# Named counts for the constant-load and per-layer parameter-load waits in the fused mixer and PEER kernel

A Trainium2 kernel in raw Bass, reviewed for correctness before it was run.

## The reference

~~~python
import jax, jax.numpy as jnp
from jax import lax
import numpy as np
D_MODEL = 1024
BATCH = 1
SEQ = 128
DEPTH = 2
DEC_BATCH = 1
DEC_SEQ = 512
PAST_LEN = 128
GRID_W = 64
N_MOD = 6
EPS = 1e-6
N_HEADS = 8
N_KV_HEADS = 2
HEAD_DIM = 64
ATTN_W = N_HEADS * HEAD_DIM
KV_W = N_KV_HEADS * HEAD_DIM
Q_BLOCK = 128
ROPE_THETA = 10000.0
HY_CH = 256
HY_GROUPS = 4
HY_SHORT = 3
HY_BANDS = 16
HY_EMB = 1 + 2 * HY_BANDS
HY_FFN = 64
HY_FILTER_STD = 0.01
HY_DECAY_MIN = 3.07
HY_DECAY_MAX = 15.35
SG_W = 256
SG_GROUPS = 4
SG_GROUP_W = SG_W // SG_GROUPS
CHUNK = 128
MIX_W = ATTN_W + HY_CH + SG_W
Q_END = ATTN_W
K_END = Q_END + KV_W
V_END = K_END + KV_W
HY_END = V_END + 3 * HY_CH
IN_W = HY_END + 2 * SG_W
PEER_HEADS = 8
N_KEYS = 128
N_EXPERTS = N_KEYS * N_KEYS
PEER_KEY_DIM = 128
PEER_HALF = PEER_KEY_DIM // 2
PEER_TOPK = 16
TOKEN_BLOCK = 128
kernel_name = 'hyena_gmlp_gqa_peer_prefix_dit_step'
F32 = jnp.float32
def rmsnorm(x, g):
    xf = x.astype(F32)
    y = xf * lax.rsqrt(jnp.mean(xf * xf, axis=-1, keepdims=True) + EPS)
    return (y * g.astype(F32)).astype(x.dtype)
def rope_2d_tables(L):
    rows = L // GRID_W
    row = jnp.broadcast_to(jnp.arange(rows, dtype=F32)[:, None], (rows, GRID_W)).reshape(L)
    col = jnp.broadcast_to(jnp.arange(GRID_W, dtype=F32)[None, :], (rows, GRID_W)).reshape(L)
    n_axis = HEAD_DIM // 4
    inv = ROPE_THETA ** (-jnp.arange(n_axis, dtype=F32) / n_axis)
    ang = jnp.concatenate([row[:, None] * inv, col[:, None] * inv], axis=-1)
    return jnp.cos(ang), jnp.sin(ang)
def apply_rope(x, cos, sin):
    B, L, H, _ = x.shape
    xp = x.astype(F32).reshape(B, L, H, HEAD_DIM // 2, 2)
    a, b = xp[..., 0], xp[..., 1]
    c = cos[None, :, None, :]
    s = sin[None, :, None, :]
    out = jnp.stack([a * c - b * s, a * s + b * c], axis=-1).reshape(B, L, H, HEAD_DIM)
    return out.astype(x.dtype)
def attention(q, k, v):
    B, Lq, H, Dh = q.shape
    G = N_HEADS // N_KV_HEADS
    nb = Lq // Q_BLOCK
    qb = q.reshape(B, nb, Q_BLOCK, N_KV_HEADS, G, Dh).transpose(1, 0, 2, 3, 4, 5)
    scale = HEAD_DIM ** -0.5
    def block(qblk):
        s = jnp.einsum('bqkgd,bskd->bkgqs', qblk, k).astype(F32) * scale
        p = jax.nn.softmax(s, axis=-1).astype(v.dtype)
        return jnp.einsum('bkgqs,bskd->bqkgd', p, v)
    o = lax.map(block, qb)
    return o.transpose(1, 0, 2, 3, 4, 5).reshape(B, Lq, H * Dh)
def short_conv(z, w, b):
    zp = jnp.pad(z, ((0, 0), (1, 1), (0, 0)))
    return zp[:, :-2] * w[0] + zp[:, 1:-1] * w[1] + zp[:, 2:] * w[2] + b
def hyena_filter_fft(L, fw1, fb1, fr1, fw2, fb2, fr2, fw3, decay):
    t = jnp.arange(L, dtype=F32)
    tn = t / (L - 1)
    w = 2.0 * jnp.pi * t / L
    f = jnp.linspace(1e-4, HY_BANDS - 1, HY_BANDS, dtype=F32)
    zf = w[:, None] * f[None, :]
    feats = jnp.concatenate([tn[:, None], jnp.cos(zf), -jnp.sin(zf)], axis=-1)
    h = jnp.sin(fr1.astype(F32) * (feats @ fw1.astype(F32) + fb1.astype(F32)))
    h = jnp.sin(fr2.astype(F32) * (h @ fw2.astype(F32) + fb2.astype(F32)))
    h = (h @ fw3.astype(F32)).reshape(L, 2, HY_CH)
    h = h * jnp.exp(-tn[:, None, None] * jnp.abs(decay.astype(F32)))
    fwd, bwd = h[:, 0], h[:, 1]
    full = jnp.concatenate([fwd, jnp.zeros((1, HY_CH), F32), bwd[:0:-1]], axis=0)
    return jnp.fft.rfft(full, axis=0)
def hyena(z, P):
    B, L, _ = z.shape
    z = short_conv(z, P['hy_conv_w'], P['hy_conv_b'])
    x0, x1, v = jnp.split(z, 3, axis=-1)
    u = (x1 * v).astype(F32)
    Hf = hyena_filter_fft(L, P['hy_fw1'], P['hy_fb1'], P['hy_freq1'], P['hy_fw2'],
                          P['hy_fb2'], P['hy_freq2'], P['hy_fw3'], P['hy_decay'])
    U = jnp.fft.rfft(u, n=2 * L, axis=1)
    conv = jnp.fft.irfft(U * Hf[None], n=2 * L, axis=1)[:, :L]
    y = x0.astype(F32) * (conv + u * P['hy_skip'].astype(F32))
    return y.astype(z.dtype)
def chunk_gmlp(z, g, ws, bs):
    B, L, _ = z.shape
    u, v = jnp.split(jax.nn.gelu(z), 2, axis=-1)
    v = rmsnorm(v, g).reshape(B, L // CHUNK, CHUNK, SG_GROUPS, SG_GROUP_W)
    v = jnp.einsum('hpq,bnqhc->bnphc', ws, v) + bs.T[None, None, :, :, None]
    return u * v.reshape(B, L, SG_W)
def peer(h, wq, keys, u_tab, v_tab):
    B, L, D = h.shape
    T = B * L
    x = h.reshape(T, D)
    q = (x @ wq).reshape(T, PEER_HEADS, 2, PEER_HALF)
    s = jnp.einsum('thpd,hpnd->thpn', q, keys).astype(F32)
    s_top, i_top = lax.top_k(s, PEER_TOPK)
    cand = (s_top[:, :, 0, :, None] + s_top[:, :, 1, None, :]).reshape(T, PEER_HEADS, PEER_TOPK * PEER_TOPK)
    cidx = (i_top[:, :, 0, :, None] * N_KEYS + i_top[:, :, 1, None, :]).reshape(T, PEER_HEADS, PEER_TOPK * PEER_TOPK)
    sc, pos = lax.top_k(cand, PEER_TOPK)
    idx = jnp.take_along_axis(cidx, pos, axis=-1)
    gate = jax.nn.softmax(sc, axis=-1)
    nb = T // TOKEN_BLOCK
    E = PEER_HEADS * PEER_TOPK
    xb = x.reshape(nb, TOKEN_BLOCK, D)
    ib = idx.reshape(nb, TOKEN_BLOCK, E)
    gb = gate.reshape(nb, TOKEN_BLOCK, E).astype(x.dtype)
    def block(args):
        xt, it, gt = args
        ue = jnp.take(u_tab, it, axis=0)
        ve = jnp.take(v_tab, it, axis=0)
        a = jax.nn.gelu(jnp.einsum('td,ted->te', xt, ue))
        return jnp.einsum('te,ted->td', gt * a, ve)
    out = lax.map(block, (xb, ib, gb))
    return out.reshape(B, L, D)
def layer(x, mod, P, rope, k_ext, v_ext):
    B, L, _ = x.shape
    sh_m, sc_m, g_m, sh_f, sc_f, g_f = jnp.split(mod, N_MOD, axis=-1)
    h = rmsnorm(x, P['norm_mix_g']) * (1.0 + sc_m) + sh_m
    proj = h @ P['w_in']
    q = rmsnorm(proj[..., :Q_END].reshape(B, L, N_HEADS, HEAD_DIM), P['q_norm_g'])
    k = rmsnorm(proj[..., Q_END:K_END].reshape(B, L, N_KV_HEADS, HEAD_DIM), P['k_norm_g'])
    v = proj[..., K_END:V_END].reshape(B, L, N_KV_HEADS, HEAD_DIM)
    if rope is None:
        attn = attention(q, k, v)
    else:
        cos, sin = rope
        q_r = apply_rope(q, cos, sin)
        k_r = apply_rope(k, cos, sin)
        k_all = jnp.concatenate([k_ext.astype(k_r.dtype), k_r], axis=1)
        v_all = jnp.concatenate([v_ext.astype(v.dtype), v], axis=1)
        attn = attention(q_r, k_all, v_all)
    hy = hyena(proj[..., V_END:HY_END], P)
    sg = chunk_gmlp(proj[..., HY_END:], P['sg_norm_g'], P['sg_w'], P['sg_b'])
    mixed = jnp.concatenate([attn, hy.astype(attn.dtype), sg.astype(attn.dtype)], axis=-1) @ P['w_out']
    x = x + g_m * mixed
    h = rmsnorm(x, P['norm_ffn_g']) * (1.0 + sc_f) + sh_f
    x = x + g_f * peer(h, P['peer_wq'], P['peer_keys'], P['peer_u'], P['peer_v'])
    return x, k, v
def setup_inputs(seed: int = 0) -> dict:
    key = jax.random.key(seed)
    ks = iter(jax.random.split(key, 40))
    D = D_MODEL
    def nrm(shape, std):
        return std * jax.random.normal(next(ks), shape, jnp.float32)
    def gain(shape):
        return 1.0 + nrm(shape, 0.02)
    return {
        'x_prompt': nrm((BATCH, SEQ, D), 1.0),
        'x_sample': nrm((DEC_BATCH, DEC_SEQ, D), 1.0),
        'cache_k': nrm((DEC_BATCH, DEPTH, PAST_LEN, N_KV_HEADS, HEAD_DIM), 1.0),
        'cache_v': nrm((DEC_BATCH, DEPTH, PAST_LEN, N_KV_HEADS, HEAD_DIM), 1.0),
        'c': nrm((DEC_BATCH, D), 1.0),
        'c_ctx': nrm((D,), 1.0),
        'norm_mix_g': gain((DEPTH, D)),
        'norm_ffn_g': gain((DEPTH, D)),
        'ada_w': nrm((DEPTH, D, N_MOD * D), D ** -0.5),
        'ada_b': nrm((DEPTH, N_MOD * D), 0.01),
        'w_in': nrm((DEPTH, D, IN_W), D ** -0.5),
        'w_out': nrm((DEPTH, MIX_W, D), MIX_W ** -0.5),
        'q_norm_g': gain((DEPTH, HEAD_DIM)),
        'k_norm_g': gain((DEPTH, HEAD_DIM)),
        'hy_conv_w': nrm((DEPTH, HY_SHORT, 3 * HY_CH), HY_SHORT ** -0.5),
        'hy_conv_b': nrm((DEPTH, 3 * HY_CH), 0.01),
        'hy_fw1': nrm((DEPTH, HY_EMB, HY_FFN), HY_EMB ** -0.5),
        'hy_fb1': nrm((DEPTH, HY_FFN), 0.1),
        'hy_freq1': 1.0 + nrm((DEPTH, HY_FFN), 0.1),
        'hy_fw2': nrm((DEPTH, HY_FFN, HY_FFN), HY_FFN ** -0.5),
        'hy_fb2': nrm((DEPTH, HY_FFN), 0.1),
        'hy_freq2': 1.0 + nrm((DEPTH, HY_FFN), 0.1),
        'hy_fw3': nrm((DEPTH, HY_FFN, 2 * HY_CH), HY_FILTER_STD),
        'hy_decay': jax.random.uniform(next(ks), (DEPTH, 2, HY_CH), jnp.float32, HY_DECAY_MIN, HY_DECAY_MAX),
        'hy_skip': nrm((DEPTH, HY_CH), 1.0),
        'sg_norm_g': gain((DEPTH, SG_W)),
        'sg_w': nrm((DEPTH, SG_GROUPS, CHUNK, CHUNK), CHUNK ** -0.5),
        'sg_b': 1.0 + nrm((DEPTH, SG_GROUPS, CHUNK), 0.02),
        'peer_wq': nrm((DEPTH, D, PEER_HEADS * PEER_KEY_DIM), D ** -0.5),
        'peer_keys': nrm((DEPTH, PEER_HEADS, 2, N_KEYS, PEER_HALF), PEER_HALF ** -0.5),
        'peer_u': nrm((DEPTH, N_EXPERTS, D), D ** -0.5),
        'peer_v': nrm((DEPTH, N_EXPERTS, D), (PEER_HEADS * PEER_TOPK) ** -0.5),
    }
def reference(x_prompt, x_sample, cache_k, cache_v, c, c_ctx, norm_mix_g, norm_ffn_g, ada_w, ada_b,
              w_in, w_out, q_norm_g, k_norm_g, hy_conv_w, hy_conv_b, hy_fw1, hy_fb1, hy_freq1,
              hy_fw2, hy_fb2, hy_freq2, hy_fw3, hy_decay, hy_skip, sg_norm_g, sg_w, sg_b,
              peer_wq, peer_keys, peer_u, peer_v):
    rope = rope_2d_tables(x_sample.shape[1])
    y_p = x_prompt
    y_s = x_sample
    ks_ctx = []
    vs_ctx = []
    for l in range(DEPTH):
        P = {
            'norm_mix_g': norm_mix_g[l], 'norm_ffn_g': norm_ffn_g[l],
            'w_in': w_in[l], 'w_out': w_out[l],
            'q_norm_g': q_norm_g[l], 'k_norm_g': k_norm_g[l],
            'hy_conv_w': hy_conv_w[l], 'hy_conv_b': hy_conv_b[l],
            'hy_fw1': hy_fw1[l], 'hy_fb1': hy_fb1[l], 'hy_freq1': hy_freq1[l],
            'hy_fw2': hy_fw2[l], 'hy_fb2': hy_fb2[l], 'hy_freq2': hy_freq2[l],
            'hy_fw3': hy_fw3[l], 'hy_decay': hy_decay[l], 'hy_skip': hy_skip[l],
            'sg_norm_g': sg_norm_g[l], 'sg_w': sg_w[l], 'sg_b': sg_b[l],
            'peer_wq': peer_wq[l], 'peer_keys': peer_keys[l],
            'peer_u': peer_u[l], 'peer_v': peer_v[l],
        }
        mod_ctx = (jax.nn.silu(c_ctx)[None, :] @ ada_w[l] + ada_b[l])[:, None, :]
        mod_lat = (jax.nn.silu(c) @ ada_w[l] + ada_b[l])[:, None, :]
        y_p, k_l, v_l = layer(y_p, mod_ctx, P, None, None, None)
        ks_ctx.append(k_l)
        vs_ctx.append(v_l)
        y_s, _, _ = layer(y_s, mod_lat, P, rope, cache_k[:, l], cache_v[:, l])
    new_cache_k = jnp.stack(ks_ctx, axis=1)
    new_cache_v = jnp.stack(vs_ctx, axis=1)
    return (y_p, y_s, new_cache_k, new_cache_v)
_drawn_inputs = setup_inputs
def setup_inputs(seed=0):
    import zlib
    import numpy as np
    out = dict(_drawn_inputs(seed))
    spreads = {}
    factors = {'cache_k': 4.287,
     'cache_v': 3.649,
     'norm_ffn_g': 8.0,
     'q_norm_g': 8.0,
     'k_norm_g': 2.785,
     'hy_conv_b': 4.611,
     'hy_freq1': 3.485,
     'hy_freq2': 2.728,
     'sg_norm_g': 8.0,
     'sg_b': 8.0}
    for name, (base, spread) in spreads.items():
        noise = np.random.default_rng([zlib.crc32(name.encode()), seed]).standard_normal(out[name].shape)
        drawn = base * np.exp(spread * noise) if base else spread * noise
        out[name] = __import__('jax').numpy.asarray(drawn.astype(out[name].dtype))
    for name, factor in factors.items():
        out[name] = (out[name] * factor).astype(out[name].dtype)
    return out
~~~

## The kernel before

This version passed the check below.

Parts that the change does not touch are left out, as marked.

~~~python
from contextlib import ExitStack
import numpy as np
import concourse.bass as bass
from concourse import mybir
F32 = mybir.dt.float32
U32 = mybir.dt.uint32
ALU = mybir.AluOpType
ACT = mybir.ActivationFunctionType
AX = mybir.AxisListType
P = 128
D_MODEL = 1024
DEPTH = 2
LAT = 512
CTX = 128
TOK = LAT + CTX
PAST = 128
GRID_W = 64
EPS = 1e-6
HEAD_DIM = 64
ROPE_THETA = 10000.0
HY_CH = 256
HY_BANDS = 16
HY_EMB = 1 + 2 * HY_BANDS
HY_FFN = 64
SG_W = 256
PEER_HEADS = 8
N_KEYS = 128
TOPK = 16
N_EXPERTS = N_KEYS * N_KEYS
KC = D_MODEL // P
TILES = TOK // P
LAT_TILES = LAT // P
N_MOD_BLOCKS = 6 * D_MODEL // 512
BLOCK = 2048
SLOTS = 4
ROWS = 4
IDX_PLACES = 4
L_, C_ = 0, 1
WIDTH = (LAT, CTX)
COLS = (slice(0, LAT), slice(LAT, TOK))
NT = (LAT_TILES, 1)
TILE0 = (0, LAT_TILES)
S_GMIX = 0
S_GFFN = S_GMIX + KC
S_ADAB = S_GFFN + KC
S_QG = S_ADAB + 6 * KC
S_KG = S_QG + 1
S_CONVW = S_KG + 1
S_CONVB = S_CONVW + 18
S_FR1 = S_CONVB + 6
S_FB1 = S_FR1 + 1
S_FR2 = S_FB1 + 1
S_FB2 = S_FR2 + 1
S_SKIP = S_FB2 + 1
S_COLS = S_SKIP + 2
TWO_PI = 2.0 * np.pi
PI_HI = 6.28125
PI_MID = float(np.float32(TWO_PI - PI_HI))
PI_LO = float(np.float32(TWO_PI - PI_HI - PI_MID))
ROUND = 1.5 * 2.0 ** 23
SIN_MAX = 3.1415925
ATT_UNITS = tuple(8 * n for n in NT)
def attention_jobs(l, st):
    n_units = ATT_UNITS[st]
    jobs = [("fence", l, st, 0), ("as", l, st, 0), ("as", l, st, 1)]
    for n in range(n_units):
        jobs += [("as", l, st, n + 2)] if n + 2 < n_units else []
        jobs += [("at", l, st, n)] + ([("av", l, st, n - 1)] if n else [])
    return jobs + [("av", l, st, n_units - 1), ("fence", l, st, 1)]
def phase(l, st):
    return 2 * l + (st == L_)
def mixer_jobs(l, st):
    def js(text):
        out = []
        for word in text.split():
            kind, n = word.split(":")
            out.append((kind, l, st, int(n)))
        return out
    if st == C_:
        jobs = js("mod:0 mod:1 modT:0 mod:2 modT:1 mod:3 modT:2 mod:4 modT:3 rms:0 mod:5 modT:4 f1:0 mod:6 modT:5 f2:0 "
                  "mod:7 modT:6 f3:4 mod:8 modT:7 hf:4 mod:9 modT:8 mod:10 modT:9 mod:11 modT:10 modT:11")
        jobs += js("qk:0 vt:4 hs:0 hy:0 ko:0 hy:1 hy:2 hy:3 hy:4 hy:5 su:0 ut:0 su:1 qk:1 sp:0 hs:1 qk:2 hs:2 qk:3 sp:1 "
                   "hs:3 qk:4 df:4 hs:4 cv:0 cv:1")
    else:
        jobs = js("rms:0 f1:0 f2:0 f3:0 f3:1 f3:2 f3:3 hf:0 hf:1 hf:2 hf:3 "
                  "qk:0 vt:0 hs:0 vt:1 vt:2 rot:0 vt:3 hy:0 ck:0 hy:1 hy:2 hy:3 hy:4 hy:5 su:0 ut:0 su:1 ut:1 "
                  "qk:1 sp:0 hs:1 qk:2 rot:1 hs:2 qk:3 rot:2 hs:3 qk:4 rot:3 hs:4 sp:1 df:0 rot:4 df:1 df:2 df:3 cv:0 cv:1")
    jobs += attention_jobs(l, st)
    jobs += [("wo", l, st, j) for j in range(KC)] + [("rms", l, st, 1)] + [("wq", l, st, j) for j in range(KC)]
    jobs += [("tok", l, st, i) for i in range(2 * NT[st])]
    for i in range(2 * NT[st]):
        jobs += [("ka", l, st, i), ("kb", l, st, i)]
        jobs += start_jobs(phase(l, st)) if i == 1 and (st == L_ or l == 0) else []
    return jobs
ROOM = {"mod": 68, "modT": 8, "rms": 20, "f1": 10, "f2": 10, "f3": 10, "hf": 30, "qk": 48, "vt": 40, "hs": 5, "rot": 5,
        "ck": 2, "ko": 2, "hy": 38, "su": 53, "ut": 8, "sp": 5, "df": 12, "cv": 50, "as": 9, "at": 9, "av": 9, "wo": 53,
        "wq": 55, "tok": 6, "ka": 6, "kb": 6, "fence": 0, "stage": 0, "pick": 0, "gexp": 0}
GROUPS = ((0, C_), (0, L_), (1, C_), (1, L_))
UNITS = tuple(PEER_HEADS * NT[st] for _, st in GROUPS)
UNIT0 = tuple(sum(UNITS[:i]) for i in range(len(GROUPS)))
GROUP_TILE0 = tuple(u // PEER_HEADS for u in UNIT0)
PER_PIECE = 1
PIECES = TOPK // PER_PIECE
PICK_LINKS = (0, 5, 10, 16, 20, 23, 27)
PICK_PARTS = len(PICK_LINKS) - 1
# ... lines 106 to 130 left out
LOOP = "loop"
ORDER = mixer_jobs(0, C_)
# ... lines 133 to 154 left out
READ = {"rms": "stat_read", "mod": "modrow_ready", "modT": "mod_ready", "f1": "arg_ready", "f2": "arg_ready",
# ... lines 156 to 159 left out
BANKED = [j for j in ORDER if j[0] in READ]
BANK = {j: 2 + i % 6 for i, j in enumerate(BANKED)}
BANK_BEFORE = {j: BANKED[i - 6] for i, j in enumerate(BANKED) if i >= 6}
# ... lines 163 to 165 left out
STREAM = []
# ... lines 167 to 191 left out
AT = {block: n for n, (block, _) in enumerate(STREAM)}
def mixer_peer_kernel(nc, xT_in, cT_in, cache_k, cache_v, ada, win, wout, wq, dft, dft_ctx, small, wide, decays,
                      fw12, featsT, sgw, keysT, rope, consts, peer_u, peer_v,
                      y_prompt, y_sample, new_k, new_v):
    with ExitStack() as ctx:
        def sb(name, cols, dt=F32, parts=P):
            return ctx.enter_context(nc.sbuf_tensor(name, [parts, cols], dt))
        def sem(name):
            return ctx.enter_context(nc.semaphore(name))
# ... lines 201 to 274 left out
        SH_M, SC_M, G_M, SH_F, SC_F, G_F = range(0, 6 * KC, KC)
# ... lines 276 to 302 left out
        psum_cols = ctx.enter_context(nc.psum_tensor("psum", [P, 8 * 512], F32))
# ... lines 304 to 308 left out
        def row(table, k):
            return rows_ring[:, (table * ROWS + k % ROWS) * D_MODEL:(table * ROWS + k % ROWS + 1) * D_MODEL]
        names = """first_loaded const_loaded silu_ready zero_ready small_loaded cache_loaded cache_stored
        sq_ready sq_used stat_read rstd_ready xn_ready h_ready
        mod_mm modrow_ready modT_mm mod_ready scale_ready
# ... lines 314 to 342 left out
        KEYS = (PAST + LAT, CTX)
        HY_CHUNK = (2, 4, 3, 5, 0, 1)
# ... lines 345 to 353 left out
        TOPK_LINKS = PICK_LINKS[-1]
        STEPS_BEFORE_PLAIN = (10, *range(16, TOPK_LINKS + 1))
        block = ctx.enter_context(nc.Block())
        @block.sync
        def _(sp):
            for dst, src in ((csil, cT_in), (ident[:], consts[0])):
                sp.dma_start(dst, src).then_inc(s["first_loaded"], 16)
            def const_loads():
                for dst, src in ((xT, xT_in), (ones[:], consts[1]), (head_ones[:], consts[2]), (swap[:], consts[3]),
                                 (cos_sin, rope), (dft128, dft_ctx), (tok_const[:], consts[4][:, 0:TILES + 1 + TOPK])):
                    sp.dma_start(dst, src).then_inc(s["const_loaded"], 16)
            def small_loads(l):
                if l:
                    sp.wait_ge(s["kb_mm"], done("kb", l - 1, L_, 2 * LAT_TILES - 1))
                    sp.wait_ge(s["cv_ready"], done("cv", l - 1, L_, 1))
                for dst, src in ((par[:], small[l]), (widep[:], wide[l]), (decay, decays[l]),
                                 (fw12_place, fw12[l][:, 0:2 * HY_FFN]), (fw3, fw12[l][:, 2 * HY_FFN:]), (sgwT, sgw[l]),
                                 (feats[C_], featsT[:, LAT:TOK]), (feats[L_], featsT[:, 0:LAT])):
                    sp.dma_start(dst, src).then_inc(s["small_loaded"], 16)
                sp.dma_start(k_past[:], cache_k[l]).then_inc(s["cache_loaded"], 16)
                sp.dma_start(v_tok[:, TILES, :], cache_v[l]).then_inc(s["cache_loaded"], 16)
# ... lines 375 to 380 left out
                if n >= SLOTS:
                    name, value = STREAM[n - SLOTS][1]
                    sp.wait_ge(s[name], value)
                if kind == "keys":
                    sp.dma_start(slot(n)[:, 0:PEER_HEADS * N_KEYS], keysT[l]).then_inc(landed[n % SLOTS], 16)
                else:
                    src = dft[i] if kind in ("dft", "dftu") else {"ada": ada, "win": win, "wout": wout, "wq": wq}[kind][l][i]
                    sp.dma_start(slot(n), src).then_inc(landed[n % SLOTS], 16)
                if (kind, st, i) == ("wout", C_, 3):
                    sp.wait_ge(s["ko_ready"], l + 1)
                    sp.dma_start(new_k[l], k_out[:]).then_inc(s["cache_stored"], 16)
                    sp.wait_ge(s["vt_read"], done("vt", l, C_, LAT_TILES))
                    sp.dma_start(new_v[l], v_tok[:, LAT_TILES, :]).then_inc(s["cache_stored"], 16)
            sp.wait_ge(s["cache_stored"], 32 * DEPTH)
            for t in range(TILES):
                sp.wait_ge(s["y_copied"], t + 1)
                dst = y_sample[t * P:(t + 1) * P, :] if t < LAT_TILES else y_prompt
                sp.dma_start(dst, row(0, t % 2)).then_inc(y_stored[t % 2], 16)
            sp.wait_ge(y_stored[0], 16 * 3)
            sp.wait_ge(y_stored[1], 16 * 2)
        @block.gpsimd
        def _(pool):
            def fetch(table, grp, u, n, k):
                pool.wait_ge(s[("u_free", "v_free")[table]], (u + UNIT0[grp]) * TOPK + k + 1)
                pool.sem_inc(s["pool_tick"], 1)
                pool.indirect_dma_start(row(table, k), None, (peer_u, peer_v)[table],
                                        bass.IndirectOffsetOnAxis(ap=idx[n][:, k:k + 1], axis=0)
                                        ).then_inc(row_landed[table][k % ROWS], 16)
            def step(grp, u, n):
                known = isinstance(u, int)
                if not known or u < UNITS[grp]:
                    pool.wait_ge(s["idx_ready"], u + UNIT0[grp] + 1)
                for k in range(TOPK):
                    if not known or u < UNITS[grp]:
                        fetch(0, grp, u, n % IDX_PLACES, k)
                    if not known or u > 0:
                        fetch(1, grp, u - 1, (n - 1) % IDX_PLACES, k)
            pool.sem_inc(s["u_free"], ROWS)
            pool.sem_inc(s["v_free"], ROWS)
            for grp in range(len(GROUPS)):
                step(grp, 0, 0)
                with pool.Fori(0, UNITS[grp] // IDX_PLACES - 1) as four:
                    for n in range(1, IDX_PLACES + 1):
                        step(grp, four * IDX_PLACES + n, n)
                for u in range(UNITS[grp] - IDX_PLACES + 1, UNITS[grp] + 1):
                    step(grp, u, u)
            for table in range(2):
                for k in range(ROWS):
                    pool.wait_ge(row_landed[table][k], 16 * (TOPK // ROWS) * sum(UNITS))
        def row_value(g, k):
            return g * (16 * (TOPK // ROWS)) + 16 * (k // ROWS + 1)
        @block.tensor
        def _(pe):
            def blk(kind, l, st, i):
                n = AT[kind, l, st, i]
                pe.wait_ge(landed[n % SLOTS], 16 * (n // SLOTS + 1))
                return slot(n)
            def rms(l, st, i, g):
                first, w = KC * NUMBER["rms", l, st, i], WIDTH[st]
                if first == 0:
                    pe.wait_ge(s["const_loaded"], 16 * 7)
                for k in range(KC):
                    pe.wait_ge(s["sq_ready"], first + k + 1)
                    pe.matmul(g[:, 0:w], ones[:], sq[:, k % 2, 0:w], start=(k == 0), stop=(k == KC - 1)).then_inc(s["sq_used"], 1)
            def mod(l, st, n, g):
                for half in range(2):
                    w = blk("ada", l, st, 2 * n + half)
                    for j in range(4):
                        m = pe.matmul(g[0:2, 0:512], csil[:, 4 * half + j, :], w[:, j * 512:(j + 1) * 512],
                                      start=(half == 0 and j == 0), stop=(half == 1 and j == 3))
                m.then_inc(s["mod_mm"], 1)
            def modT(l, st, n, g):
                pe.wait_ge(s["modrow_ready"], done("mod", l, st, n))
                for j in range(4):
                    m = pe.transpose(g[:, 2 * j:2 * j + 2], mod_row[0:2, n % 2, j * P:(j + 1) * P], ident[0:2, 0:2])
                m.then_inc(s["modT_mm"], 1)
            def f1(l, st, n, g):
                pe.wait_ge(s["small_loaded"], 16 * 8 * (l + 1))
                pe.matmul(g[0:HY_FFN, 0:WIDTH[st]], fw1, feats[st], start=True, stop=True).then_inc(s["filt_mm"], 1)
            def f2(l, st, n, g):
                pe.wait_ge(s["sin_ready"], 2 * phase(l, st) + 1)
                pe.matmul(g[0:HY_FFN, 0:WIDTH[st]], fw2, sin_out[st][0:HY_FFN, 0, :], start=True, stop=True).then_inc(s["filt_mm"], 1)
            def f3(l, st, t, g):
                pe.wait_ge(s["sin_ready"], 2 * phase(l, st) + 2)
                pe.matmul(g, sin_out[st][0:HY_FFN, 1, (t - TILE0[st]) * P:(t - TILE0[st] + 1) * P], fw3, start=True, stop=True).then_inc(s["f3_mm"], 1)
            def spectrum(l, st, c, g, src, kind):
                for r in range(2):
                    out = g[:, r * HY_CH:(r + 1) * HY_CH]
                    if st == C_:
                        m = pe.matmul(out, dft128[:, r, :], src(0, r), start=True, stop=True)
                    else:
                        w = blk(kind, l, st, r)
                        for t in range(LAT_TILES):
                            m = pe.matmul(out, w[:, t * LAT + c * P:t * LAT + (c + 1) * P], src(t, r),
                                          start=(t == 0), stop=(t == LAT_TILES - 1))
                return m
            def hf(l, st, c, g):
                pe.wait_ge(s["ab_ready"], done("f3", l, st, TILE0[st] + NT[st] - 1))
                spectrum(l, st, c, g, lambda t, r: filt_ab[st][:, t, r, :], "dft").then_inc(s["hf_mm"], 1)
            def project(st, w, g, src, ready=None, first=0):
                for k in range(KC):
                    if ready:
                        pe.wait_ge(s[ready], first + k + 1)
                    m = pe.matmul(g[:, 0:WIDTH[st]], w[:, k * P:(k + 1) * P], src(k), start=(k == 0), stop=(k == KC - 1))
                return m
            def half_of(w, half):
                return w[:, half * 1024:(half + 1) * 1024]
            def from_h(st):
                return lambda k: hT[st][:, k, :]
            def from_mix(st):
                return lambda k: mix[:, k, COLS[st]]
            def qk(l, st, n, g):
                w = half_of(blk("win", l, st, 0), 0) if n == 0 else half_of(blk("win", l, st, 6 + (n - 1) // 2), (n - 1) % 2)
                project(st, w, g, from_h(st), "h_ready", KC * NUMBER["rms", l, st, 0]).then_inc(s["qk_mm"], 1)
            def vt(l, st, t, g):
                w0 = half_of(blk("win", l, st, 0), 1)
                w1 = blk("win", l, st, 1)
                a = (t - TILE0[st]) * P
                for k in range(KC):
                    x = hT[st][:, k, a:a + P]
                    pe.matmul(g[:, 0:P], x, w0[:, k * P:(k + 1) * P], start=(k == 0), stop=(k == KC - 1))
                for k in range(KC):
                    x = hT[st][:, k, a:a + P]
                    m = pe.matmul(g[:, P:3 * P], x, w1.rearrange("p (c k n) -> p c k n", c=2, k=KC)[:, :, k, :],
                                  start=(k == 0), stop=(k == KC - 1))
                m.then_inc(s["vt_mm"], 1)
            def hs(l, st, n, g):
                pe.wait_ge(s["hsq_ready"], done("qk", l, st, n))
                pe.matmul(g[:, 0:WIDTH[st]], head_ones[:], sq[:, n % 2, 0:WIDTH[st]], start=True, stop=True).then_inc(s["hs_mm"], 1)
            def rot(l, st, n, g):
                pe.wait_ge(s["qn_ready"], done("hs", l, st, n))
                pe.matmul(g, swap[:], qk_dst(st, n), start=True, stop=True).then_inc(s["rot_mm"], 1)
            def ck(l, st, n, g):
                pe.wait_ge(s["cache_loaded"], 32 * (l + 1))
                pe.transpose(g[:, 0:P], k_past[:], ident[:]).then_inc(s["ck_mm"], 1)
            def ko(l, st, n, g):
                pe.wait_ge(s["qn_ready"], done("hs", l, C_, 0))
                pe.transpose(g[:, 0:P], kT[C_], ident[:]).then_inc(s["ko_mm"], 1)
# ... lines 519 to 628 left out
                    for b in range(2):
                        m = pe.matmul(acc[:, b, :], zeros[:], cos_sin[:, 0, :], start=False, stop=True)
                    m.then_inc(s["acc_mm"], 1)
                    pe.wait_ge(s["acc_read"], latent_tile(grp, tile) + 1)
                else:
                    pe.wait_ge(s["v_free"], (tile + 1) * PEER_HEADS * TOPK + ROWS)
                for k in range(KC):
                    m = pe.transpose(acc[:, k // 4, k % 4 * P:k % 4 * P + P], out_chunk(GROUPS[grp][1], k), ident[:])
                m.then_inc(s["back_mm"], 1)
                pe.wait_ge(s["x_added"], tile + 1)
            mixers = {"rms": rms, "mod": mod, "modT": modT, "f1": f1, "f2": f2, "f3": f3, "hf": hf, "qk": qk, "vt": vt,
                      "hs": hs, "rot": rot, "ck": ck, "ko": ko, "hy": hy, "su": su, "ut": ut, "sp": sp_, "df": df, "cv": cv,
                      "wo": wo, "wq": wq_, "tok": tok, "ka": lambda *a: key(*a, 0), "kb": lambda *a: key(*a, 1)}
            unbanked = {"fence": fence, "as": att_scores, "at": att_transpose, "av": att_values}
            pe.wait_ge(s["first_loaded"], 32)
            pe.wait_ge(s["silu_ready"], 1)
            pe.wait_ge(s["zero_ready"], 1)
            for job in ORDER:
                kind, a, b, n = job
                if kind in mixers:
                    before = BANK_BEFORE.get(job)
                    if before:
                        pe.wait_ge(s[READ[before[0]]], read_value(before))
                    mixers[kind](a, b, n, psum[:, BANK[job], :])
                elif kind in unbanked:
                    unbanked[kind](a, b, n)
                elif kind == "open":
                    if GROUPS[a][1] == L_:
                        open_tile(a, tile_of(a, b))
                elif kind == "add":
                    if GROUPS[a][1] == L_:
                        add(a, UNIT0[a] + b, n)
                elif kind == "close":
                    close_tile(a, tile_of(a, b))
                elif kind == LOOP:
                    with pe.Fori(b, n) as t:
                        for kind, u, m, p in loop_steps(a, t):
                            if kind == "open":
                                open_tile(a, t + GROUP_TILE0[a])
                            elif kind == "add":
                                add(a, u + UNIT0[a], p)
                            elif kind == "close":
                                close_tile(a, t + GROUP_TILE0[a])
            for t in range(TILES):
                if t >= 4:
                    pe.wait_ge(s["y_copied"], t - 3)
                for k in range(KC):
                    m = pe.transpose(psum[:, 2 * (t % 4) + k // 4, k % 4 * P:k % 4 * P + P], xT[:, k, t * P:(t + 1) * P], ident[:])
                m.then_inc(s["y_mm"], 1)
        @block.scalar
        def _(act):
            n_link = [0]
            def link(ins):
                n_link[0] += 1
                ins.then_inc(s["act_link"], 1)
                act.wait_ge(s["act_link"], n_link[0])
            def rms(l, st, i, g):
                q, w = NUMBER["rms", l, st, i], WIDTH[st]
                first = KC * q
                if first == 0:
                    act.wait_ge(s["const_loaded"], 16 * 7)
                if i == 0 and l:
                    act.wait_ge(s["x_added"], GROUP_TILE0[phase(l - 1, st)] + NT[st])
                for k in range(KC):
                    if i:
                        act.wait_ge(s["x_ready"], done("wo", l, st, k))
                    if first + k >= 2:
                        act.wait_ge(s["sq_used"], first + k - 1)
                    act.activation(sq[:, k % 2, 0:w], xT[:, k, COLS[st]], ACT.Square).then_inc(s["sq_ready"], 1)
                act.wait_ge(s["sq_used"], first + KC)
                act.activation(rstd[:, 0:w], g[:, 0:w], ACT.Ln, bias=eps).then_inc(s["stat_read"], 1)
                act.wait_ge(s["stat_read"], q + 1)
                act.activation(rstd[:, 0:w], rstd[:, 0:w], ACT.Exp, scale=-0.5).then_inc(s["rstd_ready"], 1)
                shift, scale = ((SH_M, SC_M), (SH_F, SC_F))[i]
                act.wait_ge(s["scale_ready"], 2 * l + i + 1)
                for k in range(KC):
                    act.wait_ge(s["xn_ready"], first + k + 1)
                    act.activation(hT[st][:, k, :], hT[st][:, k, :], ACT.Identity, bias=modTs[l % 2][:, shift + k, st:st + 1],
                                   scale=modTs[l % 2][:, scale + k, st:st + 1]).then_inc(s["h_ready"], 1)
            def mod(l, st, n, g):
                q = NUMBER["mod", l, st, n]
                act.wait_ge(s["mod_mm"], q + 1)
                if q >= 2:
                    act.wait_ge(s["modT_mm"], q - 1)
                act.copy(mod_row[0:2, n % 2, :], g[0:2, :]).then_inc(s["modrow_ready"], 1)
            def sine(l, st, i):
                act.wait_ge(s["arg_ready"], 2 * phase(l, st) + i + 1)
                act.activation(sin_out[st][0:HY_FFN, i, :], sin_arg[st][0:HY_FFN, 0, :], ACT.Sin).then_inc(s["sin_ready"], 1)
            def f3(l, st, t, g):
                q = NUMBER["f3", l, st, t]
                if st == C_:
                    act.wait_ge(s["small_loaded"], 16 * 8 * (l + 1))
                    link(act.activation(decay, decay, ACT.Abs))
                if q >= 2:
                    act.wait_ge(s["ab_ready"], q - 1)
                act.activation(tmp[:, q % 2, :], decay, ACT.Exp, scale=neg_time[:, t:t + 1]).then_inc(s["env_ready"], 1)
            def hf(l, st, c, g):
                act.wait_ge(s["hf_mm"], done("hf", l, st, c))
                act.copy(filt[st][:, c - TILE0[st], :, :].rearrange("p r n -> p (r n)"), g).then_inc(s["filt_ready"], 1)
            def qk(l, st, n, g):
                act.wait_ge(s["qk_mm"], done("qk", l, st, n))
                if n >= 2:
                    act.wait_ge(s["hs_mm"], done("hs", l, st, n - 2))
                act.activation(sq[:, n % 2, 0:WIDTH[st]], g[:, 0:WIDTH[st]], ACT.Square).then_inc(s["hsq_ready"], 1)
            def hs(l, st, n, g):
                w = WIDTH[st]
                act.wait_ge(s["hs_mm"], done("hs", l, st, n))
                if n >= 2:
                    act.wait_ge(s["qn_ready"], done("hs", l, st, n - 2))
                act.activation(tmp[:, n % 2, 0:w], g[:, 0:w], ACT.Ln, bias=eps).then_inc(s["hs_read"], 1)
                act.wait_ge(s["hs_read"], done("hs", l, st, n))
                act.activation(tmp[:, n % 2, 0:w], tmp[:, n % 2, 0:w], ACT.Exp, scale=-0.5).then_inc(s["hr_ready"], 1)
            def vt(l, st, t, g):
                act.wait_ge(s["vt_mm"], done("vt", l, st, t))
                if st == C_ and l:
                    act.wait_ge(s["cache_stored"], 32 * l)
                act.copy(v_tok[:, t, :], g[:, 0:P])
                act.activation(sg_v[:, t, :], g[:, P:P + SG_W], ACT.Gelu_apprx_tanh).then_inc(s["vt_read"], 1)
                if t == TILE0[st] + NT[st] - 1:
                    act.wait_ge(s["vt_read"], done("vt", l, st, t))
                    a, b = TILE0[st], TILE0[st] + NT[st]
                    for i in range(a, b):
                        link(act.activation(sg_junk[:], sg_v[:, i, :], ACT.Square, accum_out=ssq[:, i:i + 1]))
                    link(act.activation(sg_rstd[:, a:b], ssq[:, a:b], ACT.Ln, bias=eps, scale=1.0 / SG_W))
                    act.activation(sg_rstd[:, a:b], sg_rstd[:, a:b], ACT.Exp, scale=-0.5).then_inc(s["sgr_ready"], 1)
            def ko(l, st, n, g):
                act.wait_ge(s["ko_mm"], l + 1)
                act.copy(k_out[:], g[:, 0:P]).then_inc(s["ko_ready"], 1)
            def hy(l, st, i, g):
                ph, w = phase(l, st), WIDTH[st]
                act.wait_ge(s["hy_mm"], done("hy", l, st, i))
                if i == 0:
                    act.wait_ge(s["pads_ready"], ph + 1)
                if i >= 2:
                    act.wait_ge(s["hy_conv"], 6 * ph + i - 1)
                if i == 2:
                    act.wait_ge(s["gu_ready"], 2 * ph + 1)
                cc = HY_CHUNK[i]
                act.copy(raw[st][:, i % 2, 1:1 + w], g[:, 0:w])
                act.activation(hy_dst(st, i), g[:, 0:w], ACT.Identity, bias=par[:, S_CONVB + cc:S_CONVB + cc + 1],
                               scale=par[:, S_CONVW + 6 + cc:S_CONVW + 6 + cc + 1]).then_inc(s["hy_read"], 1)
            def su(l, st, j, g):
                act.wait_ge(s["su_mm"], done("su", l, st, j))
                act.activation(mix[:, 6 + j, COLS[st]], g[:, 0:WIDTH[st]], ACT.Gelu_apprx_tanh).then_inc(s["su_ready"], 1)
            def ut(l, st, n, g):
                act.wait_ge(s["ut_mm"], done("ut", l, st, n))
                act.wait_ge(s["hy_conv"], 6 * phase(l, st) + 6)
                k = min(2, NT[st])
                act.copy(uT[st][:, 2 * n:2 * n + k, :].rearrange("p t n -> p (t n)"), g[:, 0:k * HY_CH]).then_inc(s["ut_ready"], 1)
            def wq_(l, st, j, g):
                act.wait_ge(s["wq_mm"], done("wq", l, st, j))
                act.copy(mix[:, j, COLS[st]], g[:, 0:WIDTH[st]]).then_inc(s["pq_ready"], 1)
# ... lines 781 to 812 left out
                if p == 0:
                    act.wait_ge(s["w_ready"], g + 1)
                for k in range(PER_PIECE * p, PER_PIECE * (p + 1)):
                    act.wait_ge(s["v_free"], g * TOPK + ROWS + k - 3)
                    act.activation(diag[:, k % 4, :], ident[:], ACT.Copy, scale=wts[:, k:k + 1]).then_inc(s["diag_ready"], 1)
            def close_tile(grp, tile):
                act.wait_ge(s["acc_mm"], latent_tile(grp, tile) + 1)
                act.copy(out_tok[L_], acc).then_inc(s["acc_read"], 1)
            act.wait_ge(s["first_loaded"], 32)
            act.activation(csil, csil, ACT.Silu).then_inc(s["silu_ready"], 1)
            for job in ORDER:
                kind, a, b, n = job
                if kind in jobs:
                    jobs[kind](a, b, n, psum[:, BANK[job], :])
                elif kind == "as":
                    if n < 2:
                        att_exp(a, b, n)
                elif kind == "at":
                    att_copy(a, b, n)
                    if n + 2 < ATT_UNITS[b]:
                        att_exp(a, b, n + 2)
                elif kind == "stage":
                    stage(a, b)
                elif kind == "gexp":
                    gexp(a, b)
                elif kind == "weigh":
                    weigh(UNIT0[a] + b)
                elif kind == "add":
                    if GROUPS[a][1] == L_:
                        add(a, UNIT0[a] + b, n)
                elif kind == "close":
                    if GROUPS[a][1] == L_:
                        close_tile(a, tile_of(a, b))
                elif kind == LOOP:
                    with act.Fori(b, n) as t:
                        for kind, u, m, p in loop_steps(a, t):
                            if kind == "stage":
                                stage(a, u)
                            elif kind == "gexp":
                                gexp(a, u)
                            elif kind == "weigh":
                                weigh(u + UNIT0[a])
                            elif kind == "add":
                                add(a, u + UNIT0[a], p)
                            elif kind == "close":
                                close_tile(a, t + GROUP_TILE0[a])
            for t in range(TILES):
                act.wait_ge(s["y_mm"], t + 1)
                if t >= 2:
                    act.wait_ge(y_stored[t % 2], 16 * (t // 2))
                act.copy(row(0, t % 2), psum_cols[:, t % 4 * 1024:t % 4 * 1024 + 1024]).then_inc(s["y_copied"], 1)
        @block.vector
        def _(dve):
            n_link = [0]
            def link(ins):
                n_link[0] += 1
                ins.then_inc(s["dve_link"], 1)
                dve.wait_ge(s["dve_link"], n_link[0])
            def rms(l, st, i, g):
                if NUMBER["rms", l, st, i] == 0:
                    dve.wait_ge(s["const_loaded"], 16 * 7)
                dve.wait_ge(s["rstd_ready"], done("rms", l, st, i))
                for k in range(KC):
                    dve.tensor_tensor(hT[st][:, k, :], xT[:, k, COLS[st]], rstd[:, 0:WIDTH[st]], ALU.mult).then_inc(s["xn_ready"], 1)
            def modT_(l, st, n, g):
                m = modTs[l % 2]
                if n == 0:
                    dve.wait_ge(s["small_loaded"], 16 * 8 * (l + 1))
                dve.wait_ge(s["modT_mm"], done("modT", l, st, n))
                dve.tensor_tensor(m[:, 4 * n:4 * n + 4, :], g[:, 0:8].rearrange("p (j s) -> p j s", s=2),
                                  par[:, S_ADAB + 4 * n:S_ADAB + 4 * n + 4].unsqueeze(2).broadcast_to([P, 4, 2]),
                                  ALU.add).then_inc(s["mod_ready"], 1)
                dve.wait_ge(s["mod_ready"], done("modT", l, st, n))
                if n in (3, 9):
                    sc, gain = (SC_M, S_GMIX) if n == 3 else (SC_F, S_GFFN)
                    for one in range(2):
                        ins = dve.scalar_tensor_tensor(out=m[:, sc:sc + KC, one], in0=m[:, sc:sc + KC, one], scalar=1.0,
                                                       in1=par[:, gain:gain + KC], op0=ALU.add, op1=ALU.mult)
                        if one == 0:
                            link(ins)
                    ins.then_inc(s["scale_ready"], 1)
            def sine_arg(l, st, i, g):
                ph = phase(l, st)
                dve.wait_ge(s["filt_mm"], 2 * ph + i + 1)
                a, r = sin_arg[st][0:HY_FFN, 0, :], sin_arg[st][0:HY_FFN, 1, :]
                fb, fr = ((S_FB1, S_FR1), (S_FB2, S_FR2))[i]
                if i:
                    dve.wait_ge(s["sin_ready"], 2 * ph + 1)
                link(dve.tensor_scalar(a, g[0:HY_FFN, 0:WIDTH[st]], par[0:HY_FFN, fb:fb + 1], par[0:HY_FFN, fr:fr + 1], ALU.add, ALU.mult))
                link(dve.tensor_scalar(r, a, 1.0 / TWO_PI, ROUND, ALU.mult, ALU.add))
                link(dve.tensor_scalar(r, r, -ROUND, None, ALU.add))
                for c in (PI_HI, PI_MID, PI_LO):
                    link(dve.scalar_tensor_tensor(out=a, in0=r, scalar=-c, in1=a, op0=ALU.mult, op1=ALU.add))
                dve.tensor_scalar(a, a, SIN_MAX, -SIN_MAX, ALU.min, ALU.max).then_inc(s["arg_ready"], 1)
            def f3(l, st, t, g):
                q = NUMBER["f3", l, st, t]
                dve.wait_ge(s["f3_mm"], q + 1)
                dve.wait_ge(s["env_ready"], q + 1)
                if t == TILE0[st]:
                    link(dve.memset(tmp[0:1, q % 2, HY_CH:], 0.0))
                if q:
                    dve.wait_ge(s["ab_ready"], q)
                h, ab = x1[:, 0:512], filt_ab[st][:, t - TILE0[st], :, :]
                link(dve.tensor_tensor(h, g, tmp[:, q % 2, :], ALU.mult))
                dve.tensor_tensor(ab[:, 0, :], h[:, 0:HY_CH], h[:, HY_CH:], ALU.add)
                dve.tensor_tensor(ab[:, 1, :], h[:, 0:HY_CH], h[:, HY_CH:], ALU.subtract).then_inc(s["ab_ready"], 1)
            def qk(l, st, n, g):
                dve.wait_ge(s["hsq_ready"], done("qk", l, st, n))
                col = S_KG if n == 0 else S_QG
                dve.tensor_scalar(qk_dst(st, n), g[:, 0:WIDTH[st]], par[:, col:col + 1], 1.0 if n == 0 else HEAD_DIM ** -0.5,
                                  ALU.mult, ALU.mult).then_inc(s["qg_ready"], 1)
            def hs(l, st, n, g):
                dve.wait_ge(s["hr_ready"], done("hs", l, st, n))
                dve.wait_ge(s["qg_ready"], done("qk", l, st, n))
                dve.tensor_tensor(qk_dst(st, n), qk_dst(st, n), tmp[:, n % 2, 0:WIDTH[st]], ALU.mult).then_inc(s["qn_ready"], 1)
            def rot(l, st, n, g):
                q, x = NUMBER["rot", l, st, n], qk_dst(st, n)
                dve.wait_ge(s["rot_mm"], q + 1)
                if q:
                    dve.wait_ge(s["rot_ready"], q)
                if n == 4:
                    dve.wait_ge(s["y_ready"], done("df", l, st, 0))
                link(dve.tensor_tensor(work, g, cos_sin[:, 1, :], ALU.mult))
                link(dve.tensor_tensor(x, x, cos_sin[:, 0, :], ALU.mult))
                dve.tensor_tensor(x, x, work, ALU.add).then_inc(s["rot_ready"], 1)
            def vt(l, st, t, g):
                if t == TILE0[st] + NT[st] - 1:
                    dve.wait_ge(s["sgr_ready"], phase(l, st) + 1)
# ... lines 941 to 974 left out
            def df(l, st, c, g):
# ... lines 976 to 981 left out
                H = filt[st][:, c - TILE0[st], :, :].rearrange("p r n -> p (r n)")
# ... lines 983 to 1187 left out
def kernel(**inputs):
# ... lines 1189 to 1192 left out
    L = DEPTH
# ... lines 1194 to 1234 left out
    args = {k[3:]: nc.dram_tensor(k, a.shape, mybir.dt.from_np(a.dtype), kind="ExternalInput").ap() for k, a in arrays.items()}
    for k, shape in outs.items():
        args[k] = nc.dram_tensor(f"out_{k}", shape, F32, kind="ExternalOutput").ap()
# ... lines 1238 to 1243 left out
~~~

## The change

The kernel loads its constants once and its small per-layer parameters once per layer from the sync queue. The loads of each kind share one semaphore, and TensorE, ScalarE and VectorE wait for its full total. The change gives the number of loads behind each semaphore a module-level name, `CONST_LOADS` and `SMALL_LOADS`, and writes the six waits with those names instead of bare numbers. The schedule, the buffers and the arithmetic are meant to stay as they were.

~~~diff
--- before.py
+++ after.py
@@ -34,8 +34,10 @@
 BLOCK = 2048
 SLOTS = 4
 ROWS = 4
 IDX_PLACES = 4
+SMALL_LOADS = 8
+CONST_LOADS = 7
 L_, C_ = 0, 1
 WIDTH = (LAT, CTX)
 COLS = (slice(0, LAT), slice(LAT, TOK))
 NT = (LAT_TILES, 1)
@@ -437,9 +439,9 @@
                 return slot(n)
             def rms(l, st, i, g):
                 first, w = KC * NUMBER["rms", l, st, i], WIDTH[st]
                 if first == 0:
-                    pe.wait_ge(s["const_loaded"], 16 * 7)
+                    pe.wait_ge(s["const_loaded"], 16 * CONST_LOADS)
                 for k in range(KC):
                     pe.wait_ge(s["sq_ready"], first + k + 1)
                     pe.matmul(g[:, 0:w], ones[:], sq[:, k % 2, 0:w], start=(k == 0), stop=(k == KC - 1)).then_inc(s["sq_used"], 1)
             def mod(l, st, n, g):
@@ -454,9 +456,9 @@
                 for j in range(4):
                     m = pe.transpose(g[:, 2 * j:2 * j + 2], mod_row[0:2, n % 2, j * P:(j + 1) * P], ident[0:2, 0:2])
                 m.then_inc(s["modT_mm"], 1)
             def f1(l, st, n, g):
-                pe.wait_ge(s["small_loaded"], 16 * 8 * (l + 1))
+                pe.wait_ge(s["small_loaded"], 16 * SMALL_LOADS * (l + 1))
                 pe.matmul(g[0:HY_FFN, 0:WIDTH[st]], fw1, feats[st], start=True, stop=True).then_inc(s["filt_mm"], 1)
             def f2(l, st, n, g):
                 pe.wait_ge(s["sin_ready"], 2 * phase(l, st) + 1)
                 pe.matmul(g[0:HY_FFN, 0:WIDTH[st]], fw2, sin_out[st][0:HY_FFN, 0, :], start=True, stop=True).then_inc(s["filt_mm"], 1)
@@ -685,9 +687,9 @@
             def rms(l, st, i, g):
                 q, w = NUMBER["rms", l, st, i], WIDTH[st]
                 first = KC * q
                 if first == 0:
-                    act.wait_ge(s["const_loaded"], 16 * 7)
+                    act.wait_ge(s["const_loaded"], 16 * CONST_LOADS)
                 if i == 0 and l:
                     act.wait_ge(s["x_added"], GROUP_TILE0[phase(l - 1, st)] + NT[st])
                 for k in range(KC):
                     if i:
@@ -716,9 +718,9 @@
                 act.activation(sin_out[st][0:HY_FFN, i, :], sin_arg[st][0:HY_FFN, 0, :], ACT.Sin).then_inc(s["sin_ready"], 1)
             def f3(l, st, t, g):
                 q = NUMBER["f3", l, st, t]
                 if st == C_:
-                    act.wait_ge(s["small_loaded"], 16 * 8 * (l + 1))
+                    act.wait_ge(s["small_loaded"], 16 * SMALL_LOADS * (l + 1))
                     link(act.activation(decay, decay, ACT.Abs))
                 if q >= 2:
                     act.wait_ge(s["ab_ready"], q - 1)
                 act.activation(tmp[:, q % 2, :], decay, ACT.Exp, scale=neg_time[:, t:t + 1]).then_inc(s["env_ready"], 1)
@@ -869,16 +871,16 @@
                 ins.then_inc(s["dve_link"], 1)
                 dve.wait_ge(s["dve_link"], n_link[0])
             def rms(l, st, i, g):
                 if NUMBER["rms", l, st, i] == 0:
-                    dve.wait_ge(s["const_loaded"], 16 * 7)
+                    dve.wait_ge(s["const_loaded"], 16 * CONST_LOADS)
                 dve.wait_ge(s["rstd_ready"], done("rms", l, st, i))
                 for k in range(KC):
                     dve.tensor_tensor(hT[st][:, k, :], xT[:, k, COLS[st]], rstd[:, 0:WIDTH[st]], ALU.mult).then_inc(s["xn_ready"], 1)
             def modT_(l, st, n, g):
                 m = modTs[l % 2]
                 if n == 0:
-                    dve.wait_ge(s["small_loaded"], 16 * 8 * (l + 1))
+                    dve.wait_ge(s["small_loaded"], 16 * SMALL_LOADS * (l + 1))
                 dve.wait_ge(s["modT_mm"], done("modT", l, st, n))
                 dve.tensor_tensor(m[:, 4 * n:4 * n + 4, :], g[:, 0:8].rearrange("p (j s) -> p j s", s=2),
                                   par[:, S_ADAB + 4 * n:S_ADAB + 4 * n + 4].unsqueeze(2).broadcast_to([P, 4, 2]),
                                   ALU.add).then_inc(s["mod_ready"], 1)
~~~

## The check

The check is the build for the chip, then a run in the instruction-level simulator with its race detector on. The run must end, and the outputs must be finite and agree with the reference within bounds. The ways it can end:

A. it passes
B. a data race: two accesses to the same memory (SBUF, PSUM or DRAM) that nothing orders, a PSUM bank conflict among them
C. a semaphore race: a wait that different increments can meet, or an increment or clear that is not ordered with a wait and can change what the wait sees
D. deadlock or hang: instructions wait on each other for ever, whether the build finds the cycle, the simulator stops, or the run times out
E. NaN or inf turns up in an output or on the way
F. wrong values: finite, but they differ from the reference by more than the check allows
G. a read of memory that was never written or still holds another tile's data, or an access out of bounds
H. the build refuses the kernel: no space, an operand or instruction that the hardware rules do not allow, or a check of the builder such as low-precision accumulation
I. the chip stops the program with an error

## The review, before the run

The diff adds two module constants and rewrites six wait thresholds. No instruction, access pattern, tile, bank or increment changes. What can break is therefore a threshold that no longer equals the sum of its increments, a name that does not resolve, or a wait site that was changed by mistake.

**`const_loaded`.** `const_loads()` iterates over `xT`, `ones`, `head_ones`, `swap`, `cos_sin`, `dft128` and `tok_const`. That is seven DMAs, each with `.then_inc(s["const_loaded"], 16)`, for a total of 112. The new threshold is `16 * CONST_LOADS` = 16 × 7 = 112, the old value. It appears in `rms` on TensorE, ScalarE and VectorE, each under the same first-use condition as before. A higher threshold would hang and a lower one would not ask for all seven loads; neither occurs.

**`small_loaded`.** The tuple in `small_loads(l)` holds `par`, `widep`, `decay`, `fw12_place`, `fw3`, `sgwT`, `feats[C_]` and `feats[L_]`: eight DMAs, 128 per layer. The threshold `16 * SMALL_LOADS * (l + 1)` gives 128 for layer 0 and 256 for layer 1, as before. The three sites are `f1` on TensorE, `f3` on ScalarE and `modT_` on VectorE, and all three keep the `(l + 1)` factor. The two cache loads in the same function use `cache_loaded`, whose wait `32 * (l + 1)` is untouched, so they do not belong in the eight.

**Several DMAs on one semaphore.** The Trainium skill's DMA page says an intermediate count does not show which bytes have landed. Every visible wait here is for the full total of its batch, so each one covers all seven or all eight loads.

**Layer 0 waits against layer 1 increments.** Layer 1 loads start only after `sp.wait_ge(s["kb_mm"], done("kb", l - 1, L_, 2 * LAT_TILES - 1))` and `sp.wait_ge(s["cv_ready"], done("cv", l - 1, L_, 1))`. Those events come after the layer 0 consumers. The lines are unchanged, so the second 128 cannot satisfy a layer 0 wait, and the reload of `par`, `decay` and `feats` is ordered as it was.

**Name resolution.** Both names are defined at module level beside `IDX_PLACES`, before any function that reads them. The engine functions already read such globals as `KC` and `WIDTH`. The local helpers `const_loads` and `small_loads` are lower case and do not shadow them. No visible line assigns either name again. A rebinding in an omitted region is conceivable, but the earlier version had no use for these names.

**Other semaphores.** `first_loaded` still waits for 32 against two loads. `landed`, `row_landed`, `cache_stored` and `y_stored` have the same increments and waits. The ring reuse conditions on `STREAM[n - SLOTS]` and the `u_free` and `v_free` counts are not touched.

**PSUM banks.** `BANK` and `BANK_BEFORE` come from `ORDER`, which reads neither new name. The assignment is identical.

**Build, numerics and uninitialised reads.** The emitted instruction stream and its immediate wait values are the same as in the version that passed. There is no new operand, dtype or allocation, and no read moves ahead of its load.

**Least trusted place.** The constants are written by hand and are not derived from the two tuples. `SMALL_LOADS = 8` holds only while that tuple has eight entries. Counted entry by entry, both tuples match today, so the weakness concerns later edits.

Chances: A 97%, B 0.5%, C 0.5%, D 0.6%, E 0.2%, F 0.4%, G 0.3%, H 0.4%, I 0.1%.

Forecast: A

## The result

The version passed the check.

## Which parts matter

Each of these was run through the same check:

- the change without its part at lines 441 to 441 (from `pe.wait_ge(s["const_loaded"], 16 * 7)`) of the kernel before: passed the check
- the change without its part at lines 458 to 458 (from `pe.wait_ge(s["small_loaded"], 16 * 8 * (l + 1))`) of the kernel before: passed the check
- the change without its part at lines 873 to 880 (from `dve.wait_ge(s["const_loaded"], 16 * 7)`) of the kernel before: passed the check

## Why

The change holds because each rewritten wait keeps its old number. `SMALL_LOADS = 8` and `CONST_LOADS = 7` are plain integers, so `16 * CONST_LOADS` is 112 and `16 * SMALL_LOADS * (l + 1)` is 128 for `l` = 0 and 256 for `l` = 1. The printed diff touches nothing else, and the version before it passed.

**Constants.** The tuple in `const_loads()` has seven entries: `xT`, `ones`, `head_ones`, `swap`, `cos_sin`, `dft128` and the `tok_const` slice. Each DMA adds 16, which makes 112. The three `rms` functions wait for that full total, so none of these waits passes on a partial count.

- A value of 8 would ask for 128, which the seven loads never reach, and all three engines would stand at their first `rms` (not run).
- A value of 6 would ask for 96, one load short of the full total (not run).

**Parameters.** The tuple in `small_loads(l)` has eight entries, from `par[:]` to `feats[L_]`. The next two lines load `k_past` and `v_tok`, but they increment `cache_loaded`, so they must not be counted.

Suppose they were counted and the constant were 10. VectorE's `modT_` at `n == 0` and TensorE's `f1` for layer 0 would then ask for 160, while the layer 0 loads give 128. The next increments come from `small_loads(1)`, which first executes `sp.wait_ge(s["kb_mm"], done("kb", l - 1, L_, 2 * LAT_TILES - 1))`. In the job lists `modT:0` stands before `f1`, and `kb` after both. VectorE would stop first; TensorE would wait on `mod_ready` before it reuses the bank of `modT:0`, and could not pass `f1` in any case, so it would never issue the matmul that the sync queue waits for: a deadlock (not run).

**The layer factor.** All three `small_loaded` sites keep `(l + 1)`. The semaphore is never reset in the printed code, so without the factor a layer 1 wait would be met by layer 0's 128 and would not itself wait for the layer 1 loads (not run).

**Names.** Both constants stand at module level beside `IDX_PLACES`. The helpers `const_loads` and `small_loads` differ in case, so nothing printed hides the constants.

**Runs with a part left out.** The change passed without the TensorE `const_loaded` part, without the TensorE `small_loaded` part, and without the VectorE part, which covers both VectorE waits. Each of these versions mixes literals with names, and each passed. That is what equal numbers predict: no site depends on another being rewritten.

**What is not settled.** The two ScalarE parts were not left out in any run, and the two VectorE waits were not separated. For them the arithmetic and the pass of the whole change carry the argument. The runs also do not show that any single wait is needed, since every version kept all six. The loop that walks the jobs on VectorE is among the omitted lines, as is the call of `const_loads()`; both rest on the earlier pass.

## On a chip

No run on a chip is shown. The Trainium skill's DMA page says that a partial semaphore count does not tell which bytes have landed, and the code waits for the full total of each batch, so the change itself adds no new exposure there. Whatever the simulator's pass left open for the earlier version stays open for this one.

## The review in hindsight

The forecast was right. The deciding step was counting both tuples entry by entry, seven and eight, and setting 112 and 128 per layer against the old thresholds. Keeping the two `cache_loaded` DMAs out of the eight closed the likeliest miscount, and checking `(l + 1)` at all three sites closed the other.

One step is looser than the rest. The review says of the `kb_mm` and `cv_ready` waits that "Those events come after the layer 0 consumers" without tracing every consumer of `widep`, `sgwT` or `feats`. That claim was not needed: the lines are unchanged and the earlier version passed with them, as the review also notes.

## What to carry to other kernels

When a bare wait threshold is replaced by a named count, count the increments on that semaphore in the code and compare the product with the old number at every site. Leave out neighbouring DMAs that increment another semaphore. Check that any per-trip factor such as `(l + 1)` survived at each site. The Trainium skill's DMA page supports waiting for the full total, since a smaller count does not show which data has landed.
